# A change to a kernel

A Trainium2 kernel in Tile. Each change is traced through the code before it is run; then its result is given, and at the end why.

## The inputs

From the reference program:

~~~python
D_MODEL = 1024
BATCH = 1
SEQ = 1024
DEPTH = 2
N_MIXERS = 2
N_A = (DEPTH + N_MIXERS - 1) // N_MIXERS
N_B = DEPTH // N_MIXERS
RWKV_HEAD = 64
RWKV_HEADS = D_MODEL // RWKV_HEAD
D_DECAY_LORA = max(32, int(round(1.8 * D_MODEL ** 0.5 / 32)) * 32)
D_AAA_LORA = max(32, int(round(1.8 * D_MODEL ** 0.5 / 32)) * 32)
D_MV_LORA = max(32, int(round(1.3 * D_MODEL ** 0.5 / 32)) * 32)
D_GATE_LORA = max(32, int(round(0.6 * D_MODEL ** 0.8 / 32)) * 32)
GN_EPS = RWKV_HEAD * 1e-5
ATT_HEADS = 16
ATT_HEAD_DIM = D_MODEL // ATT_HEADS
KV_LATENT = 128
IDX_HEADS = 8
IDX_DIM = 64
TOPK_MAX = 256
TOPK_DIV = 4
Q_BLOCK = 128
DSA_PROJ = ATT_HEADS * ATT_HEAD_DIM + KV_LATENT + IDX_HEADS * IDX_DIM + IDX_DIM + IDX_HEADS
REL_BUCKETS = 32
REL_MAX_DIST = 128
FFN_HIDDEN = -(-8 * D_MODEL // (3 * 256)) * 256
DEEPNORM_ALPHA = (2 * DEPTH) ** 0.25
DEEPNORM_BETA = (8 * DEPTH) ** -0.25
LN_EPS = 1e-5
kernel_name = 'hybrid_rwkv7_dsa_deepnorm_adaln'
~~~

The reference program's inputs, by name, type and shape:

~~~text
x: float32 [1, 1024, 1024]
c: float32 [1, 1024]
ada_w: float32 [2, 1024, 6144]
ada_b: float32 [2, 6144]
ln_g: float32 [2, 2, 1024]
ln_b: float32 [2, 2, 1024]
ffn_w_in: float32 [2, 1024, 5632]
ffn_w_out: float32 [2, 2816, 1024]
rwkv_mu: float32 [1, 6, 1024]
rwkv_w_rkv: float32 [1, 3, 1024, 1024]
rwkv_w0: float32 [1, 1024]
rwkv_w1: float32 [1, 1024, 64]
rwkv_w2: float32 [1, 64, 1024]
rwkv_a0: float32 [1, 1024]
rwkv_a1: float32 [1, 1024, 64]
rwkv_a2: float32 [1, 64, 1024]
rwkv_v0: float32 [0, 1024]
rwkv_v1: float32 [0, 1024, 32]
rwkv_v2: float32 [0, 32, 1024]
rwkv_g1: float32 [1, 1024, 160]
rwkv_g2: float32 [1, 160, 1024]
rwkv_k_k: float32 [1, 1024]
rwkv_k_a: float32 [1, 1024]
rwkv_r_k: float32 [1, 16, 64]
rwkv_lnx_g: float32 [1, 1024]
rwkv_lnx_b: float32 [1, 1024]
rwkv_w_out: float32 [1, 1024, 1024]
dsa_w_in: float32 [1, 1024, 1736]
dsa_kv_norm: float32 [1, 128]
dsa_w_uk: float32 [1, 16, 64, 128]
dsa_w_uv: float32 [1, 16, 128, 64]
dsa_w_out: float32 [1, 1024, 1024]
rel_bias: float32 [32, 16]
~~~

## The kernel

This version passes the check below. Parts that the changes do not touch are left out, as marked.

~~~python
import math
from contextlib import ExitStack
import numpy as np
import concourse.bass as bass
import concourse.tile as tile
from concourse import mybir
from concourse._compat import with_exitstack
F32 = mybir.dt.float32
F32R = mybir.dt.float32r
BF16 = mybir.dt.bfloat16
I32 = mybir.dt.int32
I16 = mybir.dt.int16
AF = mybir.ActivationFunctionType
OP = mybir.AluOpType
AX = mybir.AxisListType
PSUM = bass.MemoryType.PSUM
P = 128
T = 1024
D = 1024
KT = D // P
HN = 512
NTT = HN // P
FH = 2816
FT = FH // P
KAPPA = math.exp(-0.5)
ALPHA = 4.0 ** 0.25
LN_EPS = 1e-5
GN_EPS = 64e-5
RMS_EPS = 1e-6
NEG = -1.0e30
LOWEST = -3.0e38
TOPK = 256
C_ID, C_CEN, C_SEL, C_M, C_M64, C_RST, C_CS, C_CN, C_E4 = 0, 128, 256, 512, 768, 832, 896, 1024, 1152
C_ALL = 1153
# ... lines 35 to 39 left out
    for ft in range(KT):
# ... lines 41 to 52 left out
    oh = np.zeros((32, 384), np.float32)
# ... lines 54 to 63 left out
def dap(ap, off, dims):
    return bass.AP(tensor=ap.tensor, offset=ap.offset + off, ap=[list(d) for d in dims])
@with_exitstack
def trunk(ctx, tc, a, out):
    nc = tc.nc
    S = ctx.enter_context
    def pool(st, name, bufs=1, space=None, side=None):
        kw = {} if space is None else {"space": space}
        if side:
            kw["side"] = side
        return st.enter_context(tc.tile_pool(name=name, bufs=bufs, reuse_waits="tile", **kw))
# ... lines 75 to 77 left out
    def banks(st, name, **bufs):
        cur.append((pool(st, name, space=PSUM), bufs))
        st.callback(cur.pop)
    def psx(tag):
        p, bufs = cur[-1]
        return p.tile([P, 512], F32, tag=tag, bufs=bufs[tag], name="ps" + tag)
# ... lines 84 to 86 left out
    mm = nc.tensor.matmul
    V = nc.vector
    A = nc.scalar
    G = nc.gpsimd
    dma = nc.sync.dma_start
    def act(o, i, f=AF.Identity, **kw):
        return A.activation(o, i, f, **kw)
    lastv = [None]
    def sub(eng, lo, x, hi):
        i = eng.tensor_tensor(lo, x, hi.bitcast(F32), op=OP.subtract)
        if eng is V:
            lastv[0] = i
    def hilo(hi, lo, x, eng=G):
        V.tensor_scalar(hi, x, 1.0, None, op0=OP.mult)
        sub(eng, lo, x, hi)
    def gmul(o, x, y):
        G.tensor_tensor(o, x, y, op=OP.mult)
    cst = cp.tile([P, C_ALL], F32, name="cst")
# ... lines 105 to 108 left out
    vf = cp.tile([P, NV1 + NV2 + 48], F32, name="vf")
    modf = cp.tile([P, 2, 48], F32, name="modf")
    sa = ExitStack()
    banks(sa, "psA", t=2, u=1, g=2, l=3)
    with ExitStack() as st:
        p0 = pool(st, "p0")
        r1 = p0.tile([P, P], F32, name="r1")
        r2 = p0.tile([P, P], F32, name="r2")
        r3 = p0.tile([P, P], F32, name="r3")
        n = 0
        for nm in ("rwkv_mu", "rwkv_w0", "rwkv_a0", "rwkv_k_k", "rwkv_k_a", "rwkv_r_k", "rwkv_lnx_g", "rwkv_lnx_b"):
# ... lines 120 to 126 left out
        c8 = p0.tile([8, P], F32, name="c8")
        dma(c8, dap(a["c"], 0, [[P, 8], [1, P]]))
        s8 = p0.tile([8, P], F32, name="s8")
# ... lines 130 to 136 left out
        csr = cp.tile([P, 8, 32], F32, name="csr")
# ... lines 138 to 143 left out
    ommu = cp.tile([P, 48], F32, name="ommu")
    V.tensor_scalar(ommu, mu, -1.0, 1.0, op0=OP.mult, op1=OP.add)
    omka = cp.tile([P, 8], F32, name="omka")
    V.tensor_scalar(omka, kav, -1.0, 1.0, op0=OP.mult, op1=OP.add)
    ones = cp.tile([P, 1], F32, name="ones")
    V.memset(ones, 1.0)
    mhalf = cp.tile([P, 8], F32, name="mhalf")
    V.memset(mhalf, -0.5)
    low = [V, V, G]
    def wst():
        return wp.tile([P, 1024], F32, tag="wst", bufs=3, name="wst")
    def split(st, n=1024, step=512):
        hi, lo = [], []
        for c in range(0, n, step):
            m = min(step, n - c)
            h_ = wp.tile([P, 512], F32R, tag="whi", bufs=5, name="whi")
            l_ = wp.tile([P, 512], F32R, tag="wlo", bufs=5, name="wlo")
            A.copy(h_[:, :m], st[:, c:c + m])
            sub(low[0], l_[:, :m], st[:, c:c + m], h_[:, :m])
            low.append(low.pop(0))
            hi.append(h_)
            lo.append(l_)
        return hi, lo
    def wcols(w, off, ld, ncol=P):
        st = wst()
        dma(st[:, :KT * ncol].rearrange("p (k n) -> p k n", n=ncol), dap(w, off, [[ld, P], [P * ld, KT], [1, ncol]]))
        kp = 512 // ncol
        hi, lo = split(st, KT * ncol, kp * ncol)
        v = lambda t: [t[k // kp][:, k % kp * ncol:k % kp * ncol + ncol] for k in range(KT)]
        return v(hi), v(lo)
    def wrows(w, k0, nk, col, ld):
        st = wst()
        dma(st[:, :nk * 512].rearrange("p (k n) -> p k n", n=512),
            dap(w, k0 * P * ld + col, [[ld, P], [P * ld, nk], [1, 512]]))
        hi, lo = split(st, nk * 512)
        return hi, lo
    def mm3(o, lh, ll, rh, rl, first, last):
        mm(o, lh, rh, start=first, stop=False)
        mm(o, lh, rl, start=False, stop=False)
        mm(o, ll, rh, start=False, stop=last)
    bank = ["g"]
    def proj_fm(w, off, ld, xhi, xlo, ncol=P, c=slice(0, 512)):
        wh, wl = wcols(w, off, ld, ncol)
        o = psx(bank[0])
        for k in range(KT):
            mm3(o[:ncol, c], wh[k], wl[k], xhi[k][:, c], xlo[k][:, c], k == 0, k == KT - 1)
        return o
    modd = [tc.dram_tile([48, P], F32, name=f"modd{l}") for l in range(2)]
    def ada(l, j0, j1, stage, tmp, tag="l"):
        for j in range(j0, j1):
# ... lines 194 to 211 left out
            yield
    def take(gen, n=1000):
        for _ in range(n):
            if next(gen, gen) is gen:
                return
    es = [slice(0, 64), slice(64, 128)]
    def weave(ga, na, gb, nb):
        ia = ib = 0
        while ga or gb:
            if ga and (not gb or ia * nb <= ib * na):
                ia += 1
                ga = None if next(ga, ga) is ga else ga
            else:
                ib += 1
                gb = None if next(gb, gb) is gb else gb
    def ada_v(l, j0, j1, stage, tmp):
        for j in range(j0, j1):
            acc = tmp()
            for k2 in range(4):
                st = stage()
                dma(st.rearrange("p (k n) -> p k n", n=512),
                    dap(a["ada_w"], l * D * 6 * D + 2 * k2 * P * 6 * D + j * 512, [[6 * D, P], [P * 6 * D, 2], [1, 512]]))
                for i in range(2):
                    k = 2 * k2 + i
                    if k == 0:
                        V.tensor_scalar(acc, st[:, 0:512], csr[:, 0, 0:1], None, op0=OP.mult)
                    else:
                        V.scalar_tensor_tensor(acc, st[:, i * 512:i * 512 + 512], csr[:, k, 0:1], acc, op0=OP.mult, op1=OP.add)
                if k2 < 3:
                    yield
            mp = pst()
            for i in range(4):
                mm(mp[:, i:i + 1], acc[:, i * P:(i + 1) * P], ones, start=i == 0, stop=True, skip_group_check=True)
            V.tensor_tensor(modf[:, l, j * 4:j * 4 + 4], mp[:, 0:4], adb[l][:, j * 4:j * 4 + 4], op=OP.add)
            yield
    def ada_done(l, tmp):
        pt = pst()
        nc.tensor.transpose(pt[:48, :P], modf[:, l, :], ident)
        r = tmp()[:48, :P]
        V.tensor_copy(r, pt[:48, :P])
        dma(modd[l], r)
    hsc = cp.tile([P, 4, 8], F32, name="hsc")
    hbi = cp.tile([P, 4, 8], F32, name="hbi")
    def hin_vec(l, s):
        i = 2 * l + s
        sh = modf[:, l, 24 * s:24 * s + 8]
        sc = modf[:, l, 24 * s + 8:24 * s + 16]
        if i == 0:
            V.tensor_scalar(hsc[:, 0, :], sc, 1.0, None, op0=OP.add)
            V.tensor_copy(hbi[:, 0, :], sh)
        else:
            pl, p_s = (i - 1) // 2, (i - 1) % 2
            V.scalar_tensor_tensor(hsc[:, i, :], sc, 1.0, lng(pl, p_s), op0=OP.add, op1=OP.mult)
            V.scalar_tensor_tensor(hbi[:, i, :], sc, 1.0, lnb(pl, p_s), op0=OP.add, op1=OP.mult)
            V.tensor_tensor(hbi[:, i, :], hbi[:, i, :], sh, op=OP.add)
    BW = 384
    bsd = tc.dram_tile([16, P * (BW + 1)], F32, name="bsd")
    def bias_table():
        st = wst()
        rb_, oh_, gr = st[0:32, 0:16], st[0:32, 128:512], st[0:16, 512:896]
        dma(rb_, a["rel_bias"])
        dma(oh_, a["onehot"])
        o = pst()
        mm(o[:16, 0:BW], rb_, oh_, start=True, stop=True)
        V.tensor_copy(gr, o[:16, 0:BW])
        dma(bsd.rearrange("h (q i) -> h q i", i=BW + 1)[:, :, 0:BW], gr[:, None, :].to_broadcast([16, P, BW]))
    with ExitStack() as st:
        ta = pool(st, "ada0")
        take(ada(0, 0, 4, lambda: ta.tile([P, D], F32, tag="ast", bufs=12, name="ast"),
                 lambda: ta.tile([P, 512], F32, tag="pm", bufs=2, name="pm")))
# ... lines 282 to 284 left out
    vad = [tc.dram_tile([P, 3, KT, HN], F32, name=f"var{h}") for h in range(2)]
    nsd = [tc.dram_tile([KT, P, HN], F32, name=f"nsd{h}") for h in range(2)]
    tsd = [tc.dram_tile([128, 64, 64], F32, name=f"tsd{h}") for h in range(2)]
# ... lines 288 to 293 left out
    f1 = cp.tile([P, KT, 16], F32, name="f1")
    f2 = cp.tile([P, KT, 16], F32, name="f2")
    hcar = cp.tile([P, KT], F32, name="hcar")
    def head_rows_out(rows, dst):
        for q in range(4):
            for r in range(2):
                dma(dst[2 * q + 8 * r:2 * q + 8 * r + 2, :], rows[32 * q + 2 * r:32 * q + 2 * r + 2, :])
    def head_bcast(t, src, ft):
        for e in range(2):
            dma(t[64 * e:64 * e + 64, :], dap(src, (2 * ft + e) * HN, [[0, 64], [1, HN]]))
    def ptile(p1, tag="tmp", bufs=7):
        return p1.tile([P, HN], F32, tag=tag, bufs=bufs, name=tag)
    def mixer(hf, p1, h):
        def mix(m, ft):
            t = ptile(p1)
            act(t, h[ft][:, 1:513], scale=ommu[:, m * 8 + ft:m * 8 + ft + 1])
            V.scalar_tensor_tensor(t, h[ft][:, 0:512], mu[:, m * 8 + ft:m * 8 + ft + 1], t, op0=OP.mult, op1=OP.add)
            return t
        return mix
    def rwkv_head(hf, p1, res):
        h = [p1.tile([P, 513], F32, tag="h", bufs=8, name="h") for _ in range(KT)]
        for ft in range(KT):
# ... lines 316 to 339 left out
        lr = lambda: p1.tile([P, 1024], F32, tag="lr", bufs=2, name="lr")
# ... lines 341 to 345 left out
        gb_ = p1.tile([P, KT, 32], F32, tag="lr2", name="lr2")
        dma(gb_, dap(a["rwkv_g1"], 128, [[160, P], [160 * P, KT], [1, 32]]))
        pa, pg, pg2 = psx("l"), psx("l"), psx("l")
        for ft in range(KT):
# ... lines 350 to 369 left out
    def rwkv_proj(hf, p1, head, between):
# ... lines 371 to 373 left out
        def mix2(m):
            hi, lo = [], []
            for ft in range(KT):
                t = mix(m, ft)
                hi.append(p1.tile([P, HN], F32R, tag="xs", bufs=20, name="xs"))
                lo.append(p1.tile([P, HN], F32R, tag="xs", bufs=20, name="xs"))
                hilo(hi[ft], lo[ft], t, V if ft % 3 == 2 else G)
            return hi, lo
# ... lines 382 to 385 left out
        def low_rank_out():
            for ft in range(KT):
# ... lines 388 to 393 left out
                av.append(p1.tile([P, HN], F32, tag="ak", bufs=16, name="av"))
# ... lines 395 to 398 left out
                d = p1.tile([P, 8, 65], F32, tag="d", bufs=8, name="d")
# ... lines 400 to 402 left out
        def spill(arr, t):
            if arr in "bk":
                for e in range(2):
                    dma(bkd[hf][64 * e:64 * e + 64, spill.ft, "bk".index(arr) ^ e, :], t[64 * e:64 * e + 64, :])
            else:
                dma(vad[hf][:, "var".index(arr), spill.ft, :], t)
# ... lines 409 to 413 left out
        for ft in range(KT):
            o = proj_fm(a["rwkv_w_rkv"], D * D + ft * P, D, xh, xl)
            kt.append(p1.tile([P, HN], F32, tag="ak", bufs=16, name="kt"))
# ... lines 417 to 427 left out
        r64 = p1.tile([P, 64], F32, tag="r64", name="r64")
        flat = lambda t: t.rearrange("a (b c) -> (a b) c", c=64)
# ... lines 430 to 434 left out
        for ft in range(KT):
# ... lines 436 to 442 left out
            em = p1.tile([P, 8, 65], F32, tag="em", bufs=2, name="em")
# ... lines 444 to 472 left out
        for ft in range(KT):
# ... lines 474 to 488 left out
    def tinv_dve(hf, tp):
        for b in range(2):
            n_ = tp.tile([P, 32, 32], F32, tag="tn", name="tn")
            x_ = tp.tile([P, 32, 32], F32, tag="tx", name="tx")
# ... lines 493 to 496 left out
            for s in range(31):
                m = 31 - s
                t_ = tp.tile([P, 256], F32, tag="tt", bufs=1, name="tt")
# ... lines 500 to 506 left out
            xt = tp.tile([P, 32, 32], F32, tag="tn", name="tn")
# ... lines 508 to 510 left out
    def tinv_merge(hf, g, tp, tag="t"):
        n1, t1, t2 = (tp.tile([P, 8, 32], F32, tag=f"m{i}", name=f"m{i}") for i in range(3))
# ... lines 513 to 518 left out
        for lh in (n1, t1):
            r_ = tp.tile([P, 8, 32], F32, tag="mr", bufs=2, name="mr")
# ... lines 521 to 528 left out
    with ExitStack() as st:
        zp = pool(st, "zp")
        zz = zp.tile([P, 1024], F32, name="zz")
        V.memset(zz, 0.0)
        for hf in range(2):
# ... lines 534 to 542 left out
        def between0(i):
            if i == 0:
                bias_table()
            if i < 8:
                take(ad, 2)
            if 8 <= i < 16:
                take(hg[1], 1)
# ... lines 550 to 575 left out
    def ln_tiles(l, s, big):
        g = gbp.tile([P, D], F32, tag="G", name="G")
        dma(g, dap(modd[l], (24 * s + 16) * P, [[0, P], [1, D]]))
        if 2 * l + s == 0:
            return g, None, None
        i = 2 * l + s - 1
        lg, lb = big(), big()
        dma(lg, dap(a["ln_g"], i * D, [[0, P], [1, D]]))
        dma(lb, dap(a["ln_b"], i * D, [[0, P], [1, D]]))
        V.tensor_scalar(lg, lg, ALPHA, None, op0=OP.mult)
        V.tensor_scalar(lb, lb, ALPHA, None, op0=OP.mult)
        return g, lg, lb
    def resid(l, s, hf, tt, lnt, r=None):
        held = r is not None
        if not held:
            r = rz.tile([P, D], F32, tag="R", bufs=4, name="R")
        i = 2 * l + s
        if i == 0:
            dma(r, a["x"][0, hf * HN + tt * P:hf * HN + tt * P + P, :])
            V.tensor_scalar(r, r, ALPHA, None, op0=OP.mult)
        else:
            if not held:
                dma(r, zd[i - 1][hf][tt * P:tt * P + P, :])
            G.tensor_tensor(r, r, lnt[1], op=OP.mult)
            G.tensor_tensor(r, r, lnt[2], op=OP.add)
        return r
    def evac_y(r, o, n, lnt, tp):
        t = tp()
        V.scalar_tensor_tensor(t, lnt[0][:, n * 512:n * 512 + 512], 1.0, o, op0=OP.add, op1=OP.mult)
        V.tensor_tensor(r[:, n * 512:n * 512 + 512], r[:, n * 512:n * 512 + 512], t, op=OP.add)
    def layernorm(l, s, hf, tt, r, tp):
        st6 = tp.tile([P, 2, 6], F32, tag="st6", bufs=2, name="st6")
        for n in range(2):
            V.bn_stats(st6[:, n, :], r[:, n * 512:n * 512 + 512])
        mv = tp.tile([P, 4], F32, tag="mv", bufs=2, name="mv")
        V.bn_aggr(mv[:, 0:2], st6)
        V.tensor_scalar(mv[:, 1:2], mv[:, 1:2], LN_EPS, None, op0=OP.add)
        G.tensor_tensor(mv[:, 2:3], mv[:, 1:2], mhalf[:, 0:1], op=OP.pow)
        V.scalar_tensor_tensor(mv[:, 3:4], mv[:, 0:1], -1.0, mv[:, 2:3], op0=OP.mult, op1=OP.mult)
        act(r, r, scale=mv[:, 2:3], bias=mv[:, 3:4])
        i = 2 * l + s
        if i == 2 or (i == 0 and hf == 0):
            pass
        elif i < 3:
            dma(zd[i][hf][tt * P:tt * P + P, :], r)
        else:
            V.tensor_tensor(r, r, fin[0], op=OP.mult)
            V.tensor_tensor(r, r, fin[1], op=OP.add)
            dma(out[0, hf * HN + tt * P:hf * HN + tt * P + P, :], r)
    fin = []
    def hin_pair(i, zt, hi, lo, c0, tmp):
        for f0 in range(0, KT, 2):
            pt = pst()
            for f in range(2):
                for j in range(2):
                    nc.tensor.transpose(pt[:, (2 * f + j) * P:(2 * f + j + 1) * P], zt[j][:, (f0 + f) * P:(f0 + f + 1) * P], ident)
            for f in range(2):
                ft, c, o = f0 + f, slice(c0, c0 + 256), pt[:, f * 256:f * 256 + 256]
                t = tmp()[:, 0:256]
                act(hi[ft][:, c], o, scale=hsc[:, i, ft:ft + 1], bias=hbi[:, i, ft:ft + 1])
                V.tensor_scalar(t, o, hsc[:, i, ft:ft + 1], hbi[:, i, ft:ft + 1], op0=OP.mult, op1=OP.add)
                V.tensor_tensor(lo[ft][:, c], t, hi[ft][:, c].bitcast(F32), op=OP.subtract)
    def out_pair(w, l, s, hf, q, xh, xl, c0, lnt, rr, tp):
        c = [slice(c0 + i * P, c0 + i * P + P) for i in range(2)]
        for n in range(2):
            o = duo(n)
            for k2 in range(KT // 2):
                wh, wl = wrows(w, 2 * k2, 2, n * 512, D)
                for i in range(2):
                    for j in range(2):
                        k = 2 * k2 + j
                        mm3(o[i], xh[k][:, c[i]], xl[k][:, c[i]], wh[j], wl[j], k == 0, k == KT - 1)
                yield
            for i in range(2):
                evac_y(rr[i], o[i], n, lnt, lambda: tp.tile([P, 512], F32, tag="yt", bufs=2, name="yt"))
        for i in range(2):
            layernorm(l, s, hf, 2 * q + i, rr[i], tp)
        yield
    def hin_prep(i, hf, zt=None):
        if zt is None:
            zt = []
            for tt in range(NTT):
                zt.append(big())
                dma(zt[tt], zd[i - 1][hf][tt * P:tt * P + P, :])
        hi, lo = [], []
        for ft in range(KT):
            pt = pst()
            for tt in range(NTT):
                nc.tensor.transpose(pt[:, tt * P:tt * P + P], zt[tt][:, ft * P:ft * P + P], ident)
            t = hf32()
            hi.append(hint())
            lo.append(hint())
            act(hi[ft], pt, scale=hsc[:, i, ft:ft + 1], bias=hbi[:, i, ft:ft + 1])
            V.tensor_scalar(t, pt, hsc[:, i, ft:ft + 1], hbi[:, i, ft:ft + 1], op0=OP.mult, op1=OP.add)
            V.tensor_tensor(lo[ft], t, hi[ft].bitcast(F32), op=OP.subtract)
        return hi, lo
    QN = 256
    flat = lambda v: v.rearrange("p a b -> p (a b)")
    one = dict(start=True, stop=True, skip_group_check=True)
    cs_ = ExitStack()
    p2 = pool(cs_, "core", side="right")
    ttp = [p2.tile([P, KT, 64], F32, name=f"ttp{i}") for i in range(2)]
    uv = [p2.tile([P, 2, KT, 64], F32, name=f"uv{i}") for i in range(2)]
    for i in range(2):
        G.memset(uv[i], 0.0)
    state = [p2.tile([P, KT, 64], F32, tag="S", bufs=2, name="S")]
    V.memset(state[0], 0.0)
    fs = ExitStack()
    fq = pool(fs, "ffnq")
    oq = lambda: fq.tile([P, QN], F32R, tag="oq", bufs=32, name="oq")
    yt = lambda: fq.tile([P, 512], F32, tag="yt", bufs=2, name="yt")
    def pre_chunk(gc, res):
        hf, c = gc // 8, gc % 8
        t = slice(c * 64, c * 64 + 64)
        w_ = uv[gc % 2]
        cbk = p2.tile([P, KT, 2, 64], F32, tag="cbk", bufs=2, name="cbk")
        cv = p2.tile([P, KT, 64], F32, tag="cv", bufs=2, name="cv")
        car = p2.tile([P, 2, KT, 64], F32, tag="car", bufs=2, name="car")
        fa = lambda v: v.rearrange("p f a t -> p (f a) t")
        dma(fa(cbk), fa(bkd[hf][:, :, :, t]))
        dma(fa(car), fa(vad[hf][:, 1:3, :, t]))
        dma(cv, vad[hf][:, 0, :, t])
        for e in range(2):
            dma(ttp[gc % 2][es[e]], dap(tsd[hf], (c * 16 + e) * 4096, [[64, 64], [2 * 4096, KT], [1, 64]]))
        g1 = [[None, None], [None, None]]
        bk = []
        for h in range(2):
            for e in range(2):
                o = psx("b")
                for i in range(4):
                    p = 4 * h + i
                    mm(o[:, i * P:i * P + P], flat(cbk[es[e], p]), car[es[e], :, p, :], **one)
                g = p2.tile([P, 4, P], F32, tag="g1", bufs=5, name="g1")
                m = cst[:, None, C_M + e * P:C_M + e * P + P].to_broadcast([P, 4, P])
                V.tensor_tensor(g, o.rearrange("p (a x) -> p a x", x=P), m, op=OP.mult)
                g1[e][h] = g
                yield
            o = psx("b")
            for i in range(4):
                nc.tensor.transpose(o[:, i * P:i * P + P], flat(cbk[:, 4 * h + i]), ident)
            b = p2.tile([P, 4, 2, 64], F32, tag="bk", bufs=3, name="bk")
            A.copy(b.rearrange("p a e j -> p (a e j)"), o)
            bk.append(b)
            yield
        o = psx("b")
        for p in range(KT):
            for e in range(2):
                mm(o[es[1 - e], p * 64:p * 64 + 64], cv[:, p, :], cst[:, C_CEN + 64 * e:C_CEN + 64 * e + 64], **one)
        for e in range(2):
            A.copy(flat(w_[es[1 - e], e]), o[es[1 - e], :])
        res += [car, g1, bk]
        yield
    def chain_chunk(gc, res, yq, st_, nxt):
        c = gc % 4
        car, g1, bk = res
        tt_, w_, s_cur = ttp[gc % 2], uv[gc % 2], state[-1]
        psc = lambda: psx("c")
        kw = dict(skip_group_check=True)
        both = [(p, e, slice(p * 64, p * 64 + 64)) for p in range(KT) for e in range(2)]
        z = psc()
        for p, e, c_ in both:
            mm(z[es[e], c_], car[es[e], 0, p, :], s_cur[es[e], p, :], start=True, stop=False, **kw)
            mm(z[es[e], c_], g1[e][p // 4][:, p % 4, 0:64], w_[:, e, p, :], start=False, stop=True, **kw)
        zs = p2.tile([P, KT, 64], F32, tag="zs", name="zs")
        V.tensor_copy(flat(zs), z)
        yield
        take(nxt, 1)
        o = psc()
        for p, e, c_ in both:
            mm(o[es[e], c_], tt_[es[e], p, :], zs[es[e], p, :], **one)
        V.tensor_copy(flat(w_[0:64, 0]), o[0:64, :])
        A.copy(flat(w_[64:128, 1]), o[64:128, :])
        yield
        if gc < 15:
            o = psc()
            for p, e, c_ in both:
                mm(o[es[e], c_], bk[p // 4][:, p % 4, e, :], w_[:, e, p, :], **one)
            s_new = p2.tile([P, KT, 64], F32, tag="S", bufs=2, name="S")
            fac = p2.tile([P, KT], F32, tag="fac", bufs=2, name="fac")
            G.tensor_tensor(fac, f1[:, :, gc], f2[:, :, gc + 1], op=OP.mult)
            V.tensor_tensor(flat(s_new), o, flat(s_cur), op=OP.add)
            V.tensor_tensor(s_new, s_new, fac[:, :, None].to_broadcast([P, KT, 64]), op=OP.mult)
            state.append(s_new)
        yield
        o = psx("b")
        for p, e, c_ in both:
            mm(o[es[e], c_], s_cur[es[e], p, :], car[es[e], 1, p, :], start=True, stop=False, **kw)
            mm(o[es[e], c_], w_[:, e, p, :], g1[e][p // 4][:, p % 4, 64:128], start=False, stop=True, **kw)
        A.copy(yq[:, :, c * 64:c * 64 + 64], o.rearrange("p (a t) -> p a t", t=64))
        sq = p2.tile([P, KT, 64], F32, tag="sq", name="sq")
        act(flat(sq), o, AF.Square)
        yield
        take(nxt, 2)
        yield
        take(nxt, 2)
        yield
        ss = psx("b")
        for p in range(KT):
            mm(ss[0:64, 2 * p:2 * p + 2], sq[:, p, :], cst[:, C_SEL:C_SEL + 2], **one)
        V.tensor_scalar(st_[:, c * 16:c * 16 + 16], ss[0:64, 0:16], 1.0 / 64, GN_EPS, op0=OP.mult, op1=OP.add)
        take(nxt)
        yield
    def post(Q, yq, st_, oh, ol):
        hf, t0 = Q // 2, Q % 2 * QN
        act(st_, st_, AF.Sqrt)
        V.reciprocal(st_, st_)
        pt = psx("b")
        for c in range(4):
            nc.tensor.transpose(pt[0:16, c * 64:c * 64 + 64], st_[:, c * 16:c * 16 + 16], ident[0:64, 0:64])
        vr = p2.tile([P, QN], F32, tag="vt", bufs=2, name="vt")[0:16, :]
        A.copy(vr, pt[0:16, 0:QN])
        dma(vrd[Q], vr)
        sg = p2.tile([P, QN], F32, tag="sg", name="sg")
        sg2 = p2.tile([P, QN], F32, tag="sg2", name="sg2")
        dma(sg, sgd[hf][0:128, t0:t0 + QN])
        for q in range(4):
            dma(sg2[32 * q:32 * q + 32, :], sgd[hf][128:160, t0:t0 + QN])
        g2b = p2.tile([P, 256], F32, tag="g2b", name="g2b")
        dma(g2b, dap(a["rwkv_g2"], 128 * D, [[256, 4], [D, 32], [1, 256]]))
        yield
        for ft in range(KT):
            r2 = p2.tile([P, QN], F32, tag="rb", bufs=2, name="rb")
            bb = p2.tile([P, QN], F32, tag="bb", bufs=2, name="bb")
            for e in range(2):
                dma(r2[es[e], :], dap(vrd[Q], (2 * ft + e) * QN, [[0, 64], [1, QN]]))
                dma(bb[es[e], :], dap(bod[hf], (2 * ft + e) * HN + t0, [[0, 64], [1, QN]]))
            vt = p2.tile([P, QN], F32, tag="vt", bufs=2, name="vt")
            dma(vt, vad[hf][:, 0, ft, t0:t0 + QN])
            o = psx("b")[:, 0:QN]
            if ft % 2 == 0:
                g2 = p2.tile([P, 256], F32, tag="g2", name="g2")
                dma(g2, a["rwkv_g2"][0, 0:128, ft * P:ft * P + 256])
            mm(o, g2[:, ft % 2 * P:ft % 2 * P + P], sg, start=True, stop=False)
            q = slice(ft // 2 * 32, ft // 2 * 32 + 32)
            mm(o, g2b[q, ft % 2 * P:ft % 2 * P + P], sg2[q, :], start=False, stop=True)
            gmul(bb, bb, vt)
            V.tensor_tensor(r2, r2, yq[:, ft, :], op=OP.mult)
            V.scalar_tensor_tensor(r2, r2, lxg[:, ft:ft + 1], bb, op0=OP.mult, op1=OP.add)
            V.scalar_tensor_tensor(r2, r2, lxb[:, ft:ft + 1], o, op0=OP.add, op1=OP.mult)
            oh.append(oq())
            ol.append(oq())
            A.copy(oh[ft], r2)
            sub(G, ol[ft], r2, oh[ft])
            yield
    def core(Q, oh, ol):
        yq = p2.tile([P, KT, QN], F32, tag="yq", name="yq")
        st_ = p2.tile([64, 64], F32, tag="st", name="st_")
        for gc in range(4 * Q, 4 * Q + 4):
            if 4 <= gc < 8:
                tinv_merge(1, gc - 4, p2, "b")
            r2 = []
            for _ in chain_chunk(gc, nxt0.pop(), yq, st_, pre_chunk(gc + 1, r2) if gc < 15 else iter(())):
                yield
            nxt0.append(r2)
        for _ in post(Q, yq, st_, oh, ol):
            yield
    FQ = ((0, 6), (6, 12), (12, 17), (17, 22))
    def gate_up(l, j, x, c, h_, l_, tp, lo, n=512):
        og = proj_fm(a["ffn_w_in"], l * D * 2 * FH + j * P, 2 * FH, *x, c=c)
        sl = tp.tile([P, n], F32, tag="sl", bufs=2, name="sl")
        act(sl[:, c], og[:, c], AF.Silu)
        yield
        ou = proj_fm(a["ffn_w_in"], l * D * 2 * FH + FH + j * P, 2 * FH, *x, c=c)
        V.tensor_tensor(sl[:, c], sl[:, c], ou[:, c], op=OP.mult)
        hilo(h_[:, c], l_[:, c], sl[:, c], lo)
        yield
    def ffn_quarter(Q, x, rr, lnt, groups):
        for g in groups:
            j0, j1 = FQ[g]
            hh, hl = [], []
            if g == 0:
                hin_pair(1, rr, *x, 0, lambda: fq.tile([P, QN], F32, tag="hf", bufs=1, name="hf"))
            for j in range(j0, j1):
                for t in (hh, hl):
                    t.append(fq.tile([P, QN], F32R, tag="hid", bufs=12, name="hid"))
                for _ in gate_up(0, j, x, slice(0, QN), hh[-1], hl[-1], fq, G, QN):
                    yield
            if g == 0:
                for i in range(2):
                    resid(0, 1, 0, 2 * Q + i, lnt, rr[i])
            for n in range(2):
                o = duo(n)
                for k2 in range(0, j1 - j0, 2):
                    nk = min(2, j1 - j0 - k2)
                    wh, wl = wrows(a["ffn_w_out"], j0 + k2, nk, n * 512, D)
                    for i in range(2):
                        for j in range(nk):
                            k = k2 + j
                            mm3(o[i], hh[k][:, i * P:i * P + P], hl[k][:, i * P:i * P + P], wh[j], wl[j], k == 0, k == j1 - j0 - 1)
                    yield
                for i in range(2):
                    evac_y(rr[i], o[i], n, lnt, yt)
        if groups[-1] == 3:
            for i in range(2):
                layernorm(0, 1, 0, 2 * Q + i, rr[i], fq)
            yield
    lnt0 = fq.tile([P, D], F32, name="gate0"), None, None
    dma(lnt0[0], dap(modd[0], 16 * P, [[0, P], [1, D]]))
    lnt1 = [fq.tile([P, D], F32, name=f"lnt{i}") for i in range(3)]
    for t, v, o in ((lnt1[0], modd[0], 40 * P), (lnt1[1], a["ln_g"], 0), (lnt1[2], a["ln_b"], 0)):
        dma(t, dap(v, o, [[0, P], [1, D]]))
    for t in lnt1[1:]:
        V.tensor_scalar(t, t, ALPHA, None, op0=OP.mult)
    x_ = [([], []) for Q in range(4)]
    rr_ = {}
    def rwkv_out(Q):
        rr_[Q] = [resid(0, 0, Q // 2, 2 * (Q % 2) + i, lnt0, None if Q < 2 else big()) for i in range(2)]
        return out_pair(a["rwkv_w_out"], 0, 0, Q // 2, Q % 2, *x_[Q], 0, lnt0, rr_[Q], fq)
    def chain(*gens):
        for g in gens:
            for _ in g():
                yield
    nxt0 = [[]]
    take(pre_chunk(0, nxt0[0]))
    weave(core(0, *x_[0]), 37, ada_v(1, 0, 12, wst, yt), 48)
    ada_done(1, yt)
    hin_vec(1, 0)
    hin_vec(1, 1)
    weave(chain(*[lambda Q=Q: core(Q, *x_[Q]) for Q in (1, 2, 3)]), 125,
          chain(lambda: rwkv_out(0), lambda: ffn_quarter(0, x_[0], rr_[0], lnt1, (0, 1, 2, 3)), lambda: rwkv_out(1),
                lambda: ffn_quarter(1, x_[1], rr_[1], lnt1, (0, 1))), 123)
    cs_.close()
    hp = pool(ctx, "hin", side="right")
    bp = pool(ctx, "big", side="right")
    big = lambda: bp.tile([P, D], F32, tag="z4", bufs=8, name="z4")
    hint = lambda: hp.tile([P, HN], F32R, tag="hin", bufs=16, name="hin")
    hf32 = lambda: bp.tile([P, HN], F32, tag="hf32", bufs=2, name="hf32")
    take(rwkv_out(2))
    take(rwkv_out(3))
    take(ffn_quarter(1, x_[1], rr_[1], lnt1, (2,)))
    x = hin_prep(1, 1)
    take(ffn_quarter(1, x_[1], rr_[1], lnt1, (3,)))
# ... lines 908 to 910 left out
    FG = ((0, 8), (8, 15), (15, 22))
    NPAIR = 5
    def ffn(l, hfs, zt=None, step=lambda gate: None, x=None):
        with ExitStack() as st:
            tp = pool(st, f"ffn{l}{hfs[0]}")
            yt = lambda: tp.tile([P, 512], F32, tag="yt", bufs=2, name="yt")
            win, wo = a["ffn_w_in"], a["ffn_w_out"]
            bi, bo_ = l * D * 2 * FH, l * FH * D
            pairs = x is not None and zt is not None
            if x is None:
                x = hin_prep(2 * l + 1, hfs[0], zt)
            def gate_up(j, c, h_, l_):
                og = proj_fm(win, bi + j * P, 2 * FH, *x, c=c)
                sl = tp.tile([P, HN], F32, tag="sl", bufs=2, name="sl")
                act(sl[:, c], og[:, c], AF.Silu)
                ou = proj_fm(win, bi + FH + j * P, 2 * FH, *x, c=c)
                V.tensor_tensor(sl[:, c], sl[:, c], ou[:, c], op=OP.mult)
                hilo(h_[:, c], l_[:, c], sl[:, c], V)
            for hf in hfs:
                for g, (j0, j1) in enumerate(FG):
                    hh, hl = [], []
                    hid = lambda: tp.tile([P, HN], F32R, tag="hid", bufs=16, name="hid")
# ... lines 933 to 951 left out
                    for tt2, n in ([(None, 0), (None, 1)] if g < 2 or l == 0 else [(0, 0), (0, 1), (1, 0), (1, 1)]):
# ... lines 953 to 963 left out
                        for i_, tt in enumerate(tts):
                            evac_y(rr[tt], o[i_], n, lnt, yt)
                        if tt2 is not None and n == 1:
                            if l == 1 and tt2 == 0:
                                fin.clear()
                                for nm in ("ln_g", "ln_b"):
                                    fin.append(big())
                                    dma(fin[-1], dap(a[nm], 3 * D, [[0, P], [1, D]]))
                            for tt in tts:
                                layernorm(l, 1, hf, tt, rr[tt], tp)
                if l == 0:
                    for tt in range(NTT):
                        layernorm(l, 1, hf, tt, rr[tt], tp)
    ffn(0, (1,), x=x)
    LDW = 1736
    win = a["dsa_w_in"]
    qd = [tc.dram_tile([KT, P, HN], F32, name=f"qd{h}") for h in range(2)]
    rcd = [tc.dram_tile([KT, 8, P], F32, name=f"rcd{h}") for h in range(2)]
    kw = ExitStack()
    with kw:
        ak = pool(kw, "attkeep")
        ckvh = ak.tile([P, 8, P], F32R, name="ckvh")
        ckvl = ak.tile([P, 8, P], F32R, name="ckvl")
        ckh = ak.tile([P, T], F32R, name="ckh")
        ckl = ak.tile([P, T], F32R, name="ckl")
        msk = {}
        for b in range(2, 8):
            msk[b] = ak.tile([P, (b + 1) * P], F32, name=f"sc{b}")
        msk[0] = cst[:, C_CN:C_CN + P]
        msk[1] = ak.tile([P, 256], F32, name="mk1")
        V.memset(msk[1][:, 0:128], 0.0)
        V.tensor_copy(msk[1][:, 128:256], cst[:, C_CN:C_CN + P])
        EV = (9, 3)
        def dsa_proj(hf, tp, kih, kil, kvn, step):
            xh, xl = hin_prep(2, hf)
            dt = lambda: tp.tile([P, HN], F32, tag="dt", bufs=3, name="dt")
# ... lines 1000 to 1006 left out
            wt = tp.tile([P, HN], F32, tag="wt", name="wt")
# ... lines 1008 to 1011 left out
            wix = tp.tile([P, 32], F32, tag="wix", bufs=2, name="wix")
            V.tensor_copy(wix, pt[:, 0:32])
            qi = []
            for i in range(4):
                o = proj_fm(win, 1152 + i * P, LDW, xh, xl)
                h_ = tp.tile([P, HN], F32R, tag="qi", bufs=8, name="qi")
                l_ = tp.tile([P, HN], F32R, tag="qi", bufs=8, name="qi")
# ... lines 1019 to 1021 left out
            def latent():
# ... lines 1023 to 1028 left out
                st_ = tp.tile([P, 12], F32, tag="rms", bufs=2, name="rms")
                jk = tp.tile([P, P], F32, tag="jk", bufs=2, name="jk")
# ... lines 1031 to 1046 left out
            def query(ft):
                o = proj_fm(win, ft * P, LDW, xh, xl)
                t = dt()
                A.copy(t, o)
                dma(qd[hf][ft], t)
                step(t)
# ... lines 1053 to 1055 left out
            for b in range(hf * 4, hf * 4 + 4):
# ... lines 1057 to 1061 left out
                for h in range(8):
# ... lines 1063 to 1067 left out
                    for s0, s1 in zip(cut, cut[1:]):
                        o = psg()
                        mm3(o[:, :s1 - s0], qh, ql, kih[r0:r0 + 64, s0:s1], kil[r0:r0 + 64, s0:s1], True, True)
                        rl = tp.tile([P, 512], F32, tag="rl", bufs=3, name="rl")
# ... lines 1072 to 1084 left out
        def topk(hf):
            bl = [b for b in range(hf * 4, hf * 4 + 4) if b >= 2]
            n = len(bl)
            key, fl, cd, gi = (ak.tile([P, n], I32, tag=f"{nm}{hf}", name=nm) for nm in ("key", "fl", "cd", "gi"))
            ct_ = ak.tile([P, n], F32, tag=f"ct{hf}", name="ct_")
# ... lines 1090 to 1106 left out
            def count(src):
                for i, b in enumerate(bl):
                    w = (b + 1) * P
                    V.tensor_scalar(jb[:, :w], src[i], cf[:, i:i + 1], 0.0, op0=OP.is_ge, op1=OP.add, accum_out=ct_[:, i:i + 1])
# ... lines 1111 to 1143 left out
            yield
        def hook(gen, per=1, first=True):
            if first:
                next(gen)
            def step(gate):
                with tc.issue_after(lastv[0].ins):
                    take(gen, per)
            return step
        def attention(hf):
            with ExitStack() as st:
# ... lines 1154 to 1156 left out
                def load_q(p):
                    q = tp.tile([P, HN], F32, tag="at", bufs=1, name="at")
                    dma(q, qd[hf][p])
                    qh = tp.tile([P, HN], F32R, tag="qh", bufs=2, name="qh")
                    ql = tp.tile([P, HN], F32R, tag="ql", bufs=2, name="ql")
                    hilo(qh, ql, q)
                    return qh, ql
                def finish(p, rb, oT):
                    rbf = rb.rearrange("p a b -> p (a b)")
                    V.tensor_tensor(rbf, rbf, oT, op=OP.mult)
                    oh.append(hint())
                    ol.append(hint())
                    hilo(oh[p], ol[p], rbf)
                q_, end = load_q(0), None
                for p in range(KT):
                    qh, ql = q_
                    uk = tp.tile([P, P], F32, tag="uk", bufs=1, name="uk")
                    dma(uk, dap(a["dsa_w_uk"], p * P * P, [[P, P], [1, P]]))
                    ukh = tp.tile([P, P], F32R, tag="ukh", bufs=2, name="ukh")
                    ukl = tp.tile([P, P], F32R, tag="ukl", bufs=2, name="ukl")
                    A.copy(ukh, uk)
                    V.tensor_tensor(ukl, uk, ukh.bitcast(F32), op=OP.subtract)
                    uvw = tp.tile([P, 2, 64], F32, tag="uvw", bufs=2, name="uvw")
                    dma(uvw, dap(a["dsa_w_uv"], 2 * p * P * 64, [[64, P], [P * 64, 2], [1, 64]]))
                    bias = tp.tile([P, 2, 256], F32, tag="bias", bufs=2, name="bias")
                    dma(bias, dap(bsd, 2 * p * P * (BW + 1) + 127, [[BW, P], [P * (BW + 1), 2], [1, 256]]))
                    sm = tp.tile([P, 16], F32, tag="sm", bufs=2, name="sm")
                    for e in range(2):
# ... lines 1185 to 1189 left out
                        lh = tp.tile([P, HN], F32R, tag="lh", bufs=2, name="lh")
                        ll = tp.tile([P, HN], F32R, tag="ll", bufs=2, name="ll")
# ... lines 1192 to 1194 left out
                        for bi in range(4):
# ... lines 1196 to 1199 left out
                            mb = tp.tile([P, 256], F32, tag="mb", bufs=3, name="mb")
                            G.tensor_tensor(mb[:, 256 - w:], msk[b][:, n - w:n], bias[:, e, 256 - w:], op=OP.add)
                            lg = big()
                            mx = tp.tile([P, 4], F32, tag="mx", bufs=8, name="mx")
# ... lines 1204 to 1221 left out
                        for s in range(nb[3]):
# ... lines 1223 to 1226 left out
                            ph = tp.tile([P, 512], F32R, tag="ph", bufs=2, name="ph")
                            pl = tp.tile([P, 512], F32R, tag="pl", bufs=2, name="pl")
# ... lines 1229 to 1240 left out
                        ols = tp.tile([P, HN], F32, tag="ols", bufs=1, name="ols")
# ... lines 1242 to 1246 left out
                    rc = tp.tile([8, P], F32, tag="rc", bufs=1, name="rc")
                    V.tensor_copy(rc, pt[:8, :P])
                    dma(rcd[hf][p], rc)
                    rb = tp.tile([P, 4, P], F32, tag="rb", name="rb")
# ... lines 1251 to 1261 left out
        with ExitStack() as st:
            tp = pool(st, "dsaproj")
            kvn = tp.tile([P, P], F32, name="kvn")
            dma(kvn, dap(a["dsa_kv_norm"], 0, [[0, P], [1, P]]))
            kih = tp.tile([P, T], F32R, name="kih")
            kil = tp.tile([P, T], F32R, name="kil")
# ... lines 1268 to 1282 left out
    ffn(1, (1,), zt, x=x)
_INS = ['x', 'c', 'ada_w', 'ada_b', 'ln_g', 'ln_b', 'ffn_w_in', 'ffn_w_out', 'rwkv_mu', 'rwkv_w_rkv', 'rwkv_w0', 'rwkv_w1',
        'rwkv_w2', 'rwkv_a0', 'rwkv_a1', 'rwkv_a2', 'rwkv_g1', 'rwkv_g2', 'rwkv_k_k', 'rwkv_k_a', 'rwkv_r_k', 'rwkv_lnx_g',
        'rwkv_lnx_b', 'rwkv_w_out', 'dsa_w_in', 'dsa_kv_norm', 'dsa_w_uk', 'dsa_w_uv', 'dsa_w_out', 'rel_bias']
def kernel(**inputs):
# ... lines 1288 to 1296 left out
    for name, v in arrays.items():
        named[f"in_{name}_dram"] = v
        args[name] = nc.dram_tensor(f"in_{name}_dram", v.shape, mybir.dt.from_np(v.dtype), kind="ExternalInput").ap()
    out = nc.dram_tensor("out_0_dram", (1, T, D), F32, kind="ExternalOutput").ap()
# ... lines 1301 to 1305 left out
~~~

## The check

Each version is built for the chip and then run in the instruction-level simulator with its race detector on. The run must end, and the outputs must be finite and agree with the reference within bounds. A version can fail by a data race, a semaphore race, a deadlock, NaN or inf, wrong values, a read of memory that it has not written, or a refusal by the build. The simulator fills memory that was never written with NaN and refuses most reads of bytes that still belong to an earlier tile. Tile gives a tile its slot at its first write; tiles of one tag take their slots in the order in which the code first writes them, while other ready work may be reordered; a deadlock over slots is found when the kernel is built.

## Change 1, to the kernel above

~~~diff
--- before.py
+++ after.py
@@ -674,29 +674,35 @@
     one = dict(start=True, stop=True, skip_group_check=True)
     cs_ = ExitStack()
     p2 = pool(cs_, "core", side="right")
-    ttp = [p2.tile([P, KT, 64], F32, name=f"ttp{i}") for i in range(2)]
+    ttp = [p2.tile([P, KT, 2, 64], F32, name=f"ttp{i}") for i in range(2)]
+    cars = [p2.tile([P, 4, KT, 64], F32, name=f"car{i}") for i in range(2)]
     uv = [p2.tile([P, 2, KT, 64], F32, name=f"uv{i}") for i in range(2)]
     for i in range(2):
         G.memset(uv[i], 0.0)
+        G.memset(ttp[i], 0.0)
+        V.memset(cars[i][64:128, 0:2], 0.0)
+        V.memset(cars[i][0:64, 2:4], 0.0)
     state = [p2.tile([P, KT, 64], F32, tag="S", bufs=2, name="S")]
     V.memset(state[0], 0.0)
     fs = ExitStack()
     fq = pool(fs, "ffnq")
-    oq = lambda: fq.tile([P, QN], F32R, tag="oq", bufs=32, name="oq")
+    oq = lambda: fq.tile([P, QN], F32R, tag="oq", bufs=16, name="oq")
     yt = lambda: fq.tile([P, 512], F32, tag="yt", bufs=2, name="yt")
+    god = [tc.dram_tile([P, KT, QN], F32, name=f"god{q}") for q in range(4)]
     def pre_chunk(gc, res):
         hf, c = gc // 8, gc % 8
         t = slice(c * 64, c * 64 + 64)
         w_ = uv[gc % 2]
         cbk = p2.tile([P, KT, 2, 64], F32, tag="cbk", bufs=2, name="cbk")
         cv = p2.tile([P, KT, 64], F32, tag="cv", bufs=2, name="cv")
-        car = p2.tile([P, 2, KT, 64], F32, tag="car", bufs=2, name="car")
+        car = cars[gc % 2]
         fa = lambda v: v.rearrange("p f a t -> p (f a) t")
         dma(fa(cbk), fa(bkd[hf][:, :, :, t]))
-        dma(fa(car), fa(vad[hf][:, 1:3, :, t]))
+        for e in range(2):
+            dma(fa(car[es[e], 2 * e:2 * e + 2]), fa(vad[hf][es[e], 1:3, :, t]))
         dma(cv, vad[hf][:, 0, :, t])
         for e in range(2):
-            dma(ttp[gc % 2][es[e]], dap(tsd[hf], (c * 16 + e) * 4096, [[64, 64], [2 * 4096, KT], [1, 64]]))
+            dma(ttp[gc % 2][es[e], :, e, :], dap(tsd[hf], (c * 16 + e) * 4096, [[64, 64], [2 * 4096, KT], [1, 64]]))
         g1 = [[None, None], [None, None]]
         bk = []
         for h in range(2):
@@ -704,7 +710,7 @@
                 o = psx("b")
                 for i in range(4):
                     p = 4 * h + i
-                    mm(o[:, i * P:i * P + P], flat(cbk[es[e], p]), car[es[e], :, p, :], **one)
+                    mm(o[:, i * P:i * P + P], flat(cbk[es[e], p]), car[es[e], 2 * e:2 * e + 2, p, :], **one)
                 g = p2.tile([P, 4, P], F32, tag="g1", bufs=5, name="g1")
                 m = cst[:, None, C_M + e * P:C_M + e * P + P].to_broadcast([P, 4, P])
                 V.tensor_tensor(g, o.rearrange("p (a x) -> p a x", x=P), m, op=OP.mult)
@@ -734,7 +740,7 @@
         both = [(p, e, slice(p * 64, p * 64 + 64)) for p in range(KT) for e in range(2)]
         z = psc()
         for p, e, c_ in both:
-            mm(z[es[e], c_], car[es[e], 0, p, :], s_cur[es[e], p, :], start=True, stop=False, **kw)
+            mm(z[es[e], c_], car[:, 2 * e, p, :], s_cur[:, p, :], start=True, stop=False, **kw)
             mm(z[es[e], c_], g1[e][p // 4][:, p % 4, 0:64], w_[:, e, p, :], start=False, stop=True, **kw)
         zs = p2.tile([P, KT, 64], F32, tag="zs", name="zs")
         V.tensor_copy(flat(zs), z)
@@ -742,7 +748,7 @@
         take(nxt, 1)
         o = psc()
         for p, e, c_ in both:
-            mm(o[es[e], c_], tt_[es[e], p, :], zs[es[e], p, :], **one)
+            mm(o[es[e], c_], tt_[:, p, e, :], zs[:, p, :], **one)
         V.tensor_copy(flat(w_[0:64, 0]), o[0:64, :])
         A.copy(flat(w_[64:128, 1]), o[64:128, :])
         yield
@@ -759,7 +765,7 @@
         yield
         o = psx("b")
         for p, e, c_ in both:
-            mm(o[es[e], c_], s_cur[es[e], p, :], car[es[e], 1, p, :], start=True, stop=False, **kw)
+            mm(o[es[e], c_], s_cur[:, p, :], car[:, 2 * e + 1, p, :], start=True, stop=False, **kw)
             mm(o[es[e], c_], w_[:, e, p, :], g1[e][p // 4][:, p % 4, 64:128], start=False, stop=True, **kw)
         A.copy(yq[:, :, c * 64:c * 64 + 64], o.rearrange("p (a t) -> p a t", t=64))
         sq = p2.tile([P, KT, 64], F32, tag="sq", name="sq")
@@ -775,7 +781,7 @@
         V.tensor_scalar(st_[:, c * 16:c * 16 + 16], ss[0:64, 0:16], 1.0 / 64, GN_EPS, op0=OP.mult, op1=OP.add)
         take(nxt)
         yield
-    def post(Q, yq, st_, oh, ol):
+    def post(Q, yq, st_):
         hf, t0 = Q // 2, Q % 2 * QN
         act(st_, st_, AF.Sqrt)
         V.reciprocal(st_, st_)
@@ -812,12 +818,9 @@
             V.tensor_tensor(r2, r2, yq[:, ft, :], op=OP.mult)
             V.scalar_tensor_tensor(r2, r2, lxg[:, ft:ft + 1], bb, op0=OP.mult, op1=OP.add)
             V.scalar_tensor_tensor(r2, r2, lxb[:, ft:ft + 1], o, op0=OP.add, op1=OP.mult)
-            oh.append(oq())
-            ol.append(oq())
-            A.copy(oh[ft], r2)
-            sub(G, ol[ft], r2, oh[ft])
+            dma(god[Q][:, ft, :], r2)
             yield
-    def core(Q, oh, ol):
+    def core(Q):
         yq = p2.tile([P, KT, QN], F32, tag="yq", name="yq")
         st_ = p2.tile([64, 64], F32, tag="st", name="st_")
         for gc in range(4 * Q, 4 * Q + 4):
@@ -827,7 +830,7 @@
             for _ in chain_chunk(gc, nxt0.pop(), yq, st_, pre_chunk(gc + 1, r2) if gc < 15 else iter(())):
                 yield
             nxt0.append(r2)
-        for _ in post(Q, yq, st_, oh, ol):
+        for _ in post(Q, yq, st_):
             yield
     FQ = ((0, 6), (6, 12), (12, 17), (17, 22))
     def gate_up(l, j, x, c, h_, l_, tp, lo, n=512):
@@ -839,7 +842,7 @@
         V.tensor_tensor(sl[:, c], sl[:, c], ou[:, c], op=OP.mult)
         hilo(h_[:, c], l_[:, c], sl[:, c], lo)
         yield
-    def ffn_quarter(Q, x, rr, lnt, groups):
+    def ffn_quarter(Q, x, rr, groups):
         for g in groups:
             j0, j1 = FQ[g]
             hh, hl = [], []
@@ -851,8 +854,12 @@
                 for _ in gate_up(0, j, x, slice(0, QN), hh[-1], hl[-1], fq, G, QN):
                     yield
             if g == 0:
-                for i in range(2):
-                    resid(0, 1, 0, 2 * Q + i, lnt, rr[i])
+                for nm, op in (("ln_g", OP.mult), ("ln_b", OP.add)):
+                    t = wst()
+                    dma(t, dap(a[nm], 0, [[0, P], [1, D]]))
+                    V.tensor_scalar(t, t, ALPHA, None, op0=OP.mult)
+                    for i in range(2):
+                        G.tensor_tensor(rr[i], rr[i], t, op=op)
             for n in range(2):
                 o = duo(n)
                 for k2 in range(0, j1 - j0, 2):
@@ -864,21 +871,24 @@
                             mm3(o[i], hh[k][:, i * P:i * P + P], hl[k][:, i * P:i * P + P], wh[j], wl[j], k == 0, k == j1 - j0 - 1)
                     yield
                 for i in range(2):
-                    evac_y(rr[i], o[i], n, lnt, yt)
+                    evac_y(rr[i], o[i], n, (gate1,), yt)
         if groups[-1] == 3:
             for i in range(2):
                 layernorm(0, 1, 0, 2 * Q + i, rr[i], fq)
             yield
     lnt0 = fq.tile([P, D], F32, name="gate0"), None, None
     dma(lnt0[0], dap(modd[0], 16 * P, [[0, P], [1, D]]))
-    lnt1 = [fq.tile([P, D], F32, name=f"lnt{i}") for i in range(3)]
-    for t, v, o in ((lnt1[0], modd[0], 40 * P), (lnt1[1], a["ln_g"], 0), (lnt1[2], a["ln_b"], 0)):
-        dma(t, dap(v, o, [[0, P], [1, D]]))
-    for t in lnt1[1:]:
-        V.tensor_scalar(t, t, ALPHA, None, op0=OP.mult)
-    x_ = [([], []) for Q in range(4)]
+    gate1 = fq.tile([P, D], F32, name="gate1")
+    dma(gate1, dap(modd[0], 40 * P, [[0, P], [1, D]]))
+    x_ = [None] * 4
     rr_ = {}
     def rwkv_out(Q):
+        x_[Q] = [oq() for _ in range(KT)], [oq() for _ in range(KT)]
+        y = fq.tile([P, KT, QN], F32, tag="yo", name="yo")
+        dma(y, god[Q])
+        for k in range(KT):
+            A.copy(x_[Q][0][k], y[:, k])
+            sub((V, G)[k % 2], x_[Q][1][k], y[:, k], x_[Q][0][k])
         rr_[Q] = [resid(0, 0, Q // 2, 2 * (Q % 2) + i, lnt0, None if Q < 2 else big()) for i in range(2)]
         return out_pair(a["rwkv_w_out"], 0, 0, Q // 2, Q % 2, *x_[Q], 0, lnt0, rr_[Q], fq)
     def chain(*gens):
@@ -887,13 +897,13 @@
                 yield
     nxt0 = [[]]
     take(pre_chunk(0, nxt0[0]))
-    weave(core(0, *x_[0]), 37, ada_v(1, 0, 12, wst, yt), 48)
+    weave(core(0), 37, ada_v(1, 0, 12, wst, yt), 48)
     ada_done(1, yt)
     hin_vec(1, 0)
     hin_vec(1, 1)
-    weave(chain(*[lambda Q=Q: core(Q, *x_[Q]) for Q in (1, 2, 3)]), 125,
-          chain(lambda: rwkv_out(0), lambda: ffn_quarter(0, x_[0], rr_[0], lnt1, (0, 1, 2, 3)), lambda: rwkv_out(1),
-                lambda: ffn_quarter(1, x_[1], rr_[1], lnt1, (0, 1))), 123)
+    weave(chain(*[lambda Q=Q: core(Q) for Q in (1, 2, 3)]), 125,
+          chain(lambda: rwkv_out(0), lambda: ffn_quarter(0, x_[0], rr_[0], (0, 1, 2, 3)), lambda: rwkv_out(1),
+                lambda: ffn_quarter(1, x_[1], rr_[1], (0, 1))), 123)
     cs_.close()
     hp = pool(ctx, "hin", side="right")
     bp = pool(ctx, "big", side="right")
@@ -902,9 +912,9 @@
     hf32 = lambda: bp.tile([P, HN], F32, tag="hf32", bufs=2, name="hf32")
     take(rwkv_out(2))
     take(rwkv_out(3))
-    take(ffn_quarter(1, x_[1], rr_[1], lnt1, (2,)))
+    take(ffn_quarter(1, x_[1], rr_[1], (2,)))
     x = hin_prep(1, 1)
-    take(ffn_quarter(1, x_[1], rr_[1], lnt1, (3,)))
+    take(ffn_quarter(1, x_[1], rr_[1], (3,)))
     fs.close()
     sb.close()
     banks(ctx, "psC", t=2, u=2, g=3, x=1)
~~~

### Trace

Step 1. Hunks in order.
- Pool p2 setup: `ttp` becomes [P, KT, 2, 64]. New `cars` holds two fixed [P, 4, KT, 64] tiles. Memsets are added. `oq` goes from bufs=32 to bufs=16. DRAM tiles `god0` to `god3` are added.
- `pre_chunk`: `car = cars[gc % 2]` replaces the tag "car" tile. Two half-partition DMAs load car, and the ttp loads go into [es[e], :, e, :].
- `pre_chunk` matmul: the moving operand is `car[es[e], 2 * e:2 * e + 2, p, :]`.
- `chain_chunk`: three matmuls become K=128 (z, tt_·zs, s_cur·car).
- `post` and `core` lose oh/ol. The result goes out by `dma(god[Q][:, ft, :], r2)`.
- `ffn_quarter` loses lnt. The scaled residual vectors now come through `wst()`, and evac uses `(gate1,)`.
- `lnt1` is replaced by `gate1`. `x_ = [None] * 4`. `rwkv_out` allocates 16 oq tiles and a tag "yo" tile, loads god[Q] and splits it.
- Call sites change accordingly. The order of the trailing takes is unchanged.

Step 2. Are the zero halves of `cars` and `ttp` defined before the K=128 reads? `V.memset(cars[i][64:128, 0:2], 0.0)` and `V.memset(cars[i][0:64, 2:4], 0.0)` zero the off halves. The DMAs write [0:64, 0:2] for e=0 and [64:128, 2:4] for e=1, so all 128 partitions × 4 planes are defined and the zeros are never overwritten. `ttp` is memset whole, then [es[e], :, e] is loaded; off halves stay zero. The other operands are full: `state[0]` is memset and later `s_new` is written over all of P; `zs` is copied from z, whose e=0 and e=1 outputs cover both halves for every p. Zero times finite adds nothing, so the sums match. Closed by the memset lines.

Step 3. Is the plane index right? Old plane 0 was vad index 1 and plane 1 was index 2. The new e pair starts at 2e and receives `vad[hf][es[e], 1:3, :, t]`, so 2e is the old 0 and 2e+1 the old 1. z uses `car[:, 2 * e, p, :]`, y uses `car[:, 2 * e + 1, p, :]`, and g1 uses 2e:2e+2 with 2×64 = 128 columns. The lhsT `flat(cbk[es[e], p])` and this rhs start on the same partition. Indices agree.

Step 4. Could the fixed cars be overwritten early? At gc=0, chain_chunk(0) reads cars[0] and drives pre_chunk(1), which writes cars[1]. cars[0] is rewritten by pre_chunk(2), traced inside chain_chunk(1), after every read by chunk 0. Tile tracks that write-after-read on the tile. At gc=14, pre_chunk(15) writes cars[1] after chunk 13. At gc=15 the iterator is empty. No hazard remains.

Step 5. PSUM groups: z for each (p, e) still has start then stop on the same columns and half, with M=64 outputs on es[e]. K widening leaves the output and its quadrants as they were, so the accumulate bits work as before.

Step 6. Space. p2 gains 2×2 KiB for ttp, and cars take 16 KiB where two car slots took 8 KiB: +12 KiB. fq loses 16 KiB of oq and 8 KiB of lnt tiles, gains 8 KiB of yo: −16 KiB. The net is smaller by 4 KiB.

Step 7. Are god and x_ filled in time? `dma(god[Q][:, ft, :], r2)` runs for ft 0..7 and covers [P, KT, QN]. core(0) is fully traced before the second weave starts, so rwkv_out(0) reads written bytes. For rwkv_out(1), side b must first run about 9 + 69 steps; a core takes about 42 steps of side a, so core(1) is traced well before. The lambdas evaluate `x_[0]`, `rr_[0]` only when `chain` calls them, after rwkv_out set them. These reads are covered.

Step 8. The residual in `ffn_quarter`: t = wst(), DMA, scaled by ALPHA, then multiplied into rr, then ln_b likewise added. That equals `resid` with held r. It is traced after hin_pair read rr. wst has 3 slots; each t is released by its two G ops. Fine by these lines.

Step 9. The `oq` tag. Each rwkv_out writes 8 + 8 = 16 tiles, which is all 16 slots. Can x_[1] reuse x_[0]? x_[0] is last read by gate_up in group 3 of `ffn_quarter(0, ..., (0, 1, 2, 3))`, traced before rwkv_out(1). That one closes.

Step 10. Can x_[2] obtain slots? The trace order is: rwkv_out(1); `ffn_quarter(1, x_[1], rr_[1], (0, 1))`; then `take(rwkv_out(2))`; `take(rwkv_out(3))`; then `take(ffn_quarter(1, x_[1], rr_[1], (2,)))`; hin_prep; `(3,)`. Groups 2 and 3 call `gate_up(0, j, x, ...)`, whose proj_fm reads xhi[k], xlo[k] of x_[1] for j 12..21. A tile's release depends on all its accessors, so all 16 slots remain with x_[1] until those matmuls of group 3 have run. The first write `A.copy(x_[2][0][0], y[:, 0])` therefore waits for matmuls traced after it.

Step 11. Could the scheduler run groups 2 and 3 ahead? Their weights come from wcols through `wst` (3 slots), `whi` and `wlo` (5 each). Tiles of one tag are first written in code order. Before them stand the weights of rwkv_out(2): out_pair calls wrows 4 times for each of 2 n, with two 512-wide pieces each, so 16 whi and 16 wlo tiles. A whi tile is released only after its mm3, and that mm3 reads xh[k] = x_[2], which has no slot. After five whi tiles the tag is full with nothing releasing; the sixth tile of rwkv_out(2) cannot be written, nor any weight of group 2 behind it.

Step 12. The cycle: x_[2] waits for release of x_[1]; x_[1] waits for group 2 and 3 matmuls; these wait for whi slots behind rwkv_out(2)'s; those slots wait for matmuls on x_[2]. Did the earlier code avoid this? With 32 slots, x_[0]'s 16 were free for x_[2] once ffn_quarter(0) ended, while x_[1] kept its 16, and x_[3] could take x_[2]'s slots after rwkv_out(2)'s matmuls. The halved bufs removes precisely that spare set.

Step 13. Remaining: `yo` has one slot, and for Q=2 its reads are the blocked copies and subs, so Q=3's load waits too. This only joins the same cycle. Left-out parts (split's users in ffn, attention) come later and do not affect it.

Step 14. Weighing: the widened matmuls, zero halves, DRAM round trip and space all close. The slot cycle on `oq` against `whi`/`wlo` holds on every schedule, since code order within the tags is fixed, and it is found while the kernel is built. The forecast is a deadlock over slots.

Verdict before the run: it deadlocks (chance of passing: 4 in 100).

### Result

The version deadlocked.

~~~text
DeadlockException: Deadlock detected!
Tile G_21668 (needed by I-21669, InstDMACopy from kernel.py::578) is waiting for a slot of tag 'G' (without tag= or offset=, a tile's tag is its name) of pool 'gb' (bufs=1); all of that tag's slots are held by G_15684.
Tile oq_13414 (needed by I-13432, InstTensorCopy from kernel.py::890) is waiting for a slot of tag 'oq' (without tag= or offset=, a tile's tag is its name) of pool 'ffnq' (bufs=16); all of that tag's slots are held by oq_11202, oq_11203, oq_11204, oq_11205, oq_11206, oq_11207, oq_11208, oq_11209, oq_11210, oq_11211, oq_11212, oq_11213, oq_11214, oq_11215, oq_11216, oq_11217.
Tile yo_13682 (needed by I-13683, InstDMACopy from kernel.py::888) is waiting for a slot of tag 'yo' (without tag= or offset=, a tile's tag is its name) of pool 'ffnq' (bufs=1); all of that tag's slots are held by yo_13430.
Tile whi_13506 (needed by I-13508, InstTensorCopy from kernel.py::161) is waiting for a slot of tag 'whi' (without tag= or offset=, a tile's tag is its name) of pool 'w' (bufs=5); all of that tag's slots are held by whi_13458, whi_13462, whi_13480, whi_13484, whi_13502.
Tile wst_13574 (needed by I-13575, InstDMACopy from kernel.py::176) is waiting for a slot of tag 'wst' (without tag= or offset=, a tile's tag is its name) of pool 'w' (bufs=3); all of that tag's slots are held by wst_13500, wst_13522, wst_13552.
If the tiles on a line above must be live at the same time, raise bufs= for their tag or give some of them another tag.
  line 1311, in kernel: with _tile.TileContext(nc, schedule_with_timeline_sim=True) as tc:
~~~

## Trying a fix

Steps 10 to 12 found it: `oq_13414` is x_[2], the 16 holders `oq_11202` to `oq_11217` are x_[1], and `whi_13506` waits in rwkv_out(2). Groups 2 and 3 can be traced before `rwkv_out(2)`; `bufs=32` would cost 16 KiB again.

~~~diff
--- before.py
+++ after.py
@@ -911,9 +911,8 @@
     hint = lambda: hp.tile([P, HN], F32R, tag="hin", bufs=16, name="hin")
     hf32 = lambda: bp.tile([P, HN], F32, tag="hf32", bufs=2, name="hf32")
+    take(ffn_quarter(1, x_[1], rr_[1], (2, 3)))
     take(rwkv_out(2))
     take(rwkv_out(3))
-    take(ffn_quarter(1, x_[1], rr_[1], (2,)))
     x = hin_prep(1, 1)
-    take(ffn_quarter(1, x_[1], rr_[1], (3,)))
     fs.close()
     sb.close()
~~~

Every reader of x_[1] now precedes the first write of x_[2], and every reader of x_[2] precedes x_[3], so 16 slots suffice. The shared weight tags follow the same order. `hin_prep(1, 1)` still follows both writers of its input, and `z4` needs 2 + 2 + 4 = 8 slots. No space is added. The remaining risk is a second fault, in the widened matmuls or the left-out lines, that the deadlock hid; it looks small. Chance of passing: 88 in 100.

The patched version passed the check.

The run confirms that the slot cycle is gone and that no second fault that the check can see was hidden behind it; the patched version was not run on a chip. The patch cures the fault. All of change 1 stays. What it gives up is the earlier kernel's freedom to do the matmuls of `rwkv_out(2)` and `rwkv_out(3)`, and with them `hin_prep(1, 1)`, before the last FFN groups of x_[1]. No other printed `oq` user needs mending.

## Why change 1 failed

The rule that decides is that tiles of one tag are first written in code order and a slot stays held until all of its tile's accessors have run. Its first half comes from the check's text, its second from step 10 and the message. In the kernel before the change `bufs=32` protected these lines: x_[2] took the 16 slots of x_[0] while x_[1] kept its own.

On a chip. The build stops while the instructions are being ordered, so no program exists and nothing reaches a chip.

The trace in hindsight. Steps 10 to 12 decided it, and the message confirms them. Step 13's `yo` wait is in the message as well; the `G` wait was not forecast and is likely downstream.

Step 7 is false in one number: "a core takes about 42 steps of side a". `chain_chunk` yields 7 times, so four chunks give 28, and `post` adds 1 + 8, making 37. Its conclusion stands, since 37 is well below the 9 + 69 = 78 steps of the other side.

The −4 KiB of step 6 recounts correctly. The failing build settled the slot doubt only. The zero halves, plane indices and PSUM groups of steps 2 to 5 first ran in the patched version, which passed with them as change 1 wrote them.

To carry over. When a change lowers a tag's `bufs` or moves its first writes, list the sets live together at each first write, and check whether the old set's last readers are written after the new set's first write and can be held behind it, as here by weight tags that they share with the new set's readers.
